# A change to a kernel

A Trainium2 kernel in raw Bass. Each change is traced through the code before it is run; then its result is given, and at the end why.

## The inputs

From the reference program:

~~~python
D_MODEL = 1024
BATCH = 1
SEQ = 512
DEPTH = 1
EPS = 1e-6
D_MIX = D_MODEL
GLA_HEADS = 4
GLA_DK = 64
GLA_DV = 128
GLA_WIDTH = GLA_HEADS * GLA_DV
GLA_QK_WIDTH = GLA_HEADS * GLA_DK
GLA_GATE_RANK = 16
GLA_GATE_NORMALIZER = 16.0
GLA_CHUNK = 64
SSD_HEADS = 8
SSD_HEAD_DIM = 64
SSD_WIDTH = SSD_HEADS * SSD_HEAD_DIM
SSD_GROUPS = 2
SSD_STATE = 64
SSD_CONV = 4
SSD_CHUNK = 128
SSD_BC_WIDTH = SSD_GROUPS * SSD_STATE
SSD_CONV_DIM = SSD_WIDTH + 2 * SSD_BC_WIDTH
IN_SIZES = (GLA_QK_WIDTH, GLA_QK_WIDTH, GLA_WIDTH, GLA_GATE_RANK, GLA_WIDTH,
            SSD_WIDTH, SSD_CONV_DIM, SSD_HEADS)
IN_TOTAL = (2 * GLA_QK_WIDTH + 2 * GLA_WIDTH + GLA_GATE_RANK
            + SSD_WIDTH + SSD_CONV_DIM + SSD_HEADS)
PEER_HEADS = 8
PEER_KEYS = 128
PEER_EXPERTS = PEER_KEYS * PEER_KEYS
PEER_TOPK = 16
PEER_DQ = 256
PEER_HALF = PEER_DQ // 2
PEER_BLOCK = 128
CHUNK = 64
D_CONV = 1024
CONV_WIDTH = 3
HEAD_DIM = 64
N_HEADS = 16
D_ATT = N_HEADS * HEAD_DIM
Q_BLOCK = 128
def setup_inputs(seed=0):
    out = dict(first_inputs(seed))
    for name, value in second_inputs(seed + 1).items():
        if name != "x":
            out[name + "_2"] = value
    return out
def setup_inputs(seed=0):
    import zlib
    import numpy as np
    out = dict(_drawn_inputs(seed))
    spreads = {}
    factors = {'conv_b_2': 4.179, 'norm_final_g_2': 2.887}
    for name, (base, spread) in spreads.items():
        noise = np.random.default_rng([zlib.crc32(name.encode()), seed]).standard_normal(out[name].shape)
        drawn = base * np.exp(spread * noise) if base else spread * noise
        out[name] = jnp.asarray(drawn.astype(out[name].dtype))
    for name, factor in factors.items():
        out[name] = (out[name] * factor).astype(out[name].dtype)
    return out
~~~

## The kernel

This version passes the check below. Parts that the changes do not touch are left out, as marked.

~~~python
from contextlib import ExitStack
import numpy as np
import concourse.bass as bass
from concourse import mybir
F32 = mybir.dt.float32
BF16 = mybir.dt.bfloat16
I32 = mybir.dt.int32
U32 = mybir.dt.uint32
ALU = mybir.AluOpType
ACT = mybir.ActivationFunctionType
AX_X = mybir.AxisListType.X
P = 128
T = 512
TB = T // P
D = 1024
KT = D // P
# ... lines 17 to 19 left out
GH, GDK, GDV, GC = 4, 64, 128, 64
# ... lines 21 to 31 left out
AH, ADH = 16, 64
EG, EPG, DE = 4, 8, 512
NE = EG * EPG
CAP = 64
PASSES = T // CAP
CW = 2048
RING = 4
# ... lines 39 to 51 left out
N_MOE = NE * 6
MOE_RING = 12
# ... lines 54 to 65 left out
C_MOE = C_WO2 + N_WO2
# ... lines 67 to 75 left out
SM_IN, SM_F, SM_R = 40, 16, EG + NE
O_IN, O_F, O_R = 0, KT * SM_IN, KT * (SM_IN + SM_F)
# ... lines 78 to 84 left out
GATE_ROW = TD
GATES = PK // 2 * P * 2 * GATE_ROW
ZERO_PARTS = 16
# ... lines 88 to 118 left out
def build_program(nc, w_all, x_in, cols_in, small_in, rows_in, out):
    ctx = ExitStack()
    with ctx:
        def sb(name, shape, dt=F32):
            return ctx.enter_context(nc.sbuf_tensor(name, shape, dt))
        def sem(name):
            return ctx.enter_context(nc.semaphore(name))
        w_st = sb("w_st", [P, RING, CW])
        w_hi = sb("w_hi", [P, RING, CW], BF16)
        w_lo = sb("w_lo", [P, RING, CW], BF16)
        res = sb("res", [P, TB, D])
# ... lines 130 to 135 left out
        ident = sb("ident", [P, P])
# ... lines 137 to 151 left out
        ps = ctx.enter_context(nc.psum_tensor("ps", [P, 8, 512], F32))
        def col(name, i=0, n=1):
            return cols[:, _cols[name] + i:_cols[name] + i + n]
        def view(at, *shape, dt=F32):
            n = int(np.prod(shape)) * (2 if dt == BF16 else 4) // 4
            assert at + n <= ARENA, (at, n)
            v = arena[:, at:at + n]
            if dt != F32:
                v = v.bitcast(dt)
            names = "abcd"[:len(shape)]
            return v.rearrange(f"p ({' '.join(names)}) -> p {' '.join(names)}",
                               **{c: s for c, s in zip(names, shape)}) if len(shape) > 1 else v
# ... lines 164 to 214 left out
        zeros = xn_flat[:, 3584:3584 + GATE_ROW]
# ... lines 216 to 272 left out
        xeT = view(6144, 2, 2, KT, CAP, dt=BF16)
# ... lines 274 to 276 left out
        hidT = view(o, DE // P, 2, CAP, dt=BF16); o += DE // P * CAP
        y_st = view(o, 2, D); o += 2 * D
        assert o <= TB * D
        y_g = view(0, TB, 2, D)
        o = TB * 2 * D
# ... lines 282 to 292 left out
        e_of = view(o, 2, TB); o += 2 * TB
        r_exp = view(o, TB, EG + 1); o += TB * (EG + 1)
        g_sum = view(o, TB); o += TB
        w_den = view(o, TB); o += TB
# ... lines 297 to 309 stand in the diff
        tok_e = view(o, 2, TB, NE); o += 2 * TB * NE
        n_rows = view(o, 1); o += 1
        n_rows_i = view(o, 1, dt=I32); o += 1
        row_i = view(o, NE + 1, dt=I32); o += NE + 1
        row_n = view(o, NE); o += NE
        tok_1 = view(o, TB); o += TB
        idx = view(o, 2, dt=I32); o += 2
        ARENA_SLOTS = 4
        after = o + ARENA_SLOTS * CW
        s_0 = view(after, TB, CAP, dt=BF16); after += TB * CAP // 2
        r_0 = view(after, TB); after += TB
# ... lines 321 to 332 stand in the diff
        r_inv = sb("r_inv", [P, 2])
        w_ld = [sem(f"w_ld{s}") for s in range(RING)]
        w_hi_done = sem("w_hi_done")
        w_lo_done = sem("w_lo_done")
# ... lines 337 to 342 left out
        res_done, ffn_ld = sem("res_done"), sem("ffn_ld")
# ... lines 344 to 372 left out
        g_zero, place_done = sem("g_zero"), sem("place_done")
# ... lines 374 to 381 left out
        rt_mm, rt_x, rt_e, rt_pick, rt_rank, rt_dest = (sem(n) for n in ("rt_mm", "rt_x", "rt_e", "rt_pick", "rt_rank", "rt_dest"))
# ... lines 383 to 386 left out
        moe_ld = w_ld + [sem(f"moe_ld{s}") for s in range(RING, MOE_RING // 2)]
        moe_mm = sem("moe_mm")
        sil_done, hid_mul, hid_hi, hid_lo, hid_tp = (sem(n) for n in ("sil_done", "hid_mul", "hid_hi", "hid_lo", "hid_tp"))
        y_low, y_out = sem("y_low"), sem("y_out")
# ... lines 391 to 396 stand in the diff
        F_QC = F_CONV + 2 * N_CONV
        F_AO = F_QC + 2 * N_QC
        f_of = lambda n: F_QC + 2 * (n - C_QC)
        G_P1, G_WOUT, G_V2, G_WO2 = 0, 3, 5, 7
# ... lines 401 to 419 left out
        PASS = N_MOE
        moe = lambda r, i, c: r * NE + 2 * i + c
        pairs_of = lambda r, i, c: r * (NE // 2) + i + c // 2
        def moe_loads(r, i, pair):
            before = C_MOE // RING if pair < RING else 0
            return 16 * (2 * (r * (PASS // MOE_RING) + i) + (before + 2))
        def wait(eng, semaphore, count):
            if not isinstance(count, int) or count > 0:
                eng.wait_ge(semaphore, count)
        def every_expert(first, step, last, looped=NE - 2):
            def one_pass(eng, r):
                first(r)
                with eng.Fori(0, looped // 2) as i:
                    for c in (1, 2):
                        step(r, i, c)
                last(r)
            return one_pass
        def more_passes(eng, one_pass, gather=None):
            eng.wait_ge(rt_dest, 1)
            with eng.If(eng.value_load(n_rows_i[0:1, 0:1], min_val=0, max_val=T) > CAP):
# ... lines 440 to 449 stand in the diff
            eng.dma_start(g_in[:, c % 2, :, :].rearrange("p j t -> p (j t)"), gate_rows[n]).then_inc(h_ld[c % 2], 16)
        NORMS = [(2, 0), (2, 1), (3, 0), (3, 1), (2, 2), (3, 2), (2, 3), (3, 3)]
        TURNED_AFTER = {(3, 1): 0, (2, 2): 1, (2, 3): 2, (3, 3): 3}
        norm_at = {n: 2 * TB + k + 1 for k, n in enumerate(NORMS)}
# ... lines 454 to 461 left out
        def _(sp):
            for tb in range(TB):
                sp.dma_start(res[:, tb, :], x_in[tb * P:(tb + 1) * P, :]).then_inc(x_ld[tb], 16)
            sp.dma_start(cols[:, :], cols_in).then_inc(cols_ld, 16)
            for n in range(RING):
                sp.dma_start(w_st[:, n, :], w_all[n]).then_inc(w_ld[n], 16)
                if n == 0:
                    sp.dma_start(small, small_in).then_inc(small_ld, 16)
            sp.dma_start(ffn_row[:, :], rows_in[4].rearrange("o (k p) -> p (o k)", p=P), allow_slow_non_contiguous=True).then_inc(ffn_ld, 16)
            with sp.Fori(1, C_MOE // RING) as i:
                for s in range(RING):
                    sp.wait_ge(w_lo_done, i * RING + (s + 1 - RING))
                    sp.dma_start(w_st[:, s, :], w_all[i * RING + s]).then_inc(w_ld[s], 16)
            def one_pass(eng, r):
                for s in range(MOE_RING):
                    if s < RING:
                        sp.wait_ge(w_lo_done, C_MOE + r * PASS + (s + 1 - RING))
                    elif not isinstance(r, int):
                        sp.wait_ge(w_lo_done, C_MOE + r * PASS + (s + 1 - MOE_RING))
                    elif s < RING + ARENA_SLOTS:
                        sp.wait_ge(mix_lo, KT)
                    elif s < MOE_RING - 2:
                        sp.wait_ge(rt_mm, 1)
                    else:
                        sp.wait_ge(pk_lo, TB)
                    sp.dma_start(moe_st[s], w_all[C_MOE + s]).then_inc(moe_ld[s // 2], 16)
                with sp.Fori(1, PASS // MOE_RING) as i:
                    for s in range(MOE_RING):
                        sp.wait_ge(w_lo_done, C_MOE + r * PASS + i * MOE_RING + (s + 1 - MOE_RING))
                        if s % 2 == 0:
# ... lines 492 to 499 stand in the diff
            sp.wait_ge(cols_ld, 16 * (1 + TB))
        @block.gpsimd
        def _(pool):
            def load_row(n):
                if n >= 2:
                    pool.wait_ge(row_used, n - 1)
                pool.dma_start(row[:, n % 2, :], rows_in[n].to_broadcast([P, D])).then_inc(row_ld[n % 2], 16)
            load_row(0)
            pool.memset(ident[:, :], 0.0)
# ... lines 509 to 513 left out
            pool.affine_select(out=ident[:, :], in_=ident[:, :], compare_op=ALU.not_equal, fill=1.0, base=0,
                               pattern=[[-1, P]], channel_multiplier=1)
            pool.affine_select(out=tri_le[:, :], in_=ones[:, :], compare_op=ALU.is_ge, fill=0.0, base=0,
# ... lines 517 to 519 left out
            pool.affine_select(out=neg_gt[:, :], in_=neg_gt[:, :], compare_op=ALU.is_ge, fill=NEG, base=0,
# ... lines 521 to 529 left out
            pool.tensor_copy(ident_b[:, :], ident[:, :]).then_inc(const_step, 1)
# ... lines 531 to 535 left out
                load_row(n)
            pool.wait_ge(tp_done, KT)
            pool.memset(zeros, 0.0).then_inc(const_step, 1)
            pool.wait_ge(const_step, 4)
            cells = gate_dram[0:GATES].rearrange("(p a x) -> p a x", p=P, x=GATE_ROW)
# ... lines 541 to 546 stand in the diff
            gate_cells = gate_dram.rearrange("(r o) -> r o", o=1)
# ... lines 548 to 554 stand in the diff
                    pool.wait_ge(u_out, 2 * n + 2 + (k % SPREAD_PER_CHUNK > 0))
                if k % (SLOTS // PARTS) == 0:
                    pool.wait_ge(place_done, k * PARTS // SLOTS + 1)
                spread(k // SLOTS + 1, k % SLOTS)
            acts = act_dram.rearrange("n p (t o) -> (n p t) o", o=1)
            values_in = w_all.rearrange("n p (j d) -> (n p j) d", j=2)
            def load_act(k):
                pool.indirect_dma_start(act_0[:, k:k + 1], None, acts,
                                        bass.IndirectOffsetOnAxis(ap=h_idx[:, k:k + 1], axis=0)).then_inc(act_ld[k // ROWS % 2], 16)
            def load_value(k):
                pool.indirect_dma_start(v_rows[k % ROWS], None, values_in,
                                        bass.IndirectOffsetOnAxis(ap=v_idx[:, k:k + 1], axis=0)).then_inc(row_in[k % ROWS], 16)
# ... lines 567 to 594 left out
            def gather(p, rows=idx):
                pool.indirect_dma_start(x_g[0:CAP, p, :, :].rearrange("p a d -> p (a d)"), None, x_dram,
                                        bass.IndirectOffsetOnAxis(ap=rows[0:CAP, p:p + 1], axis=0),
                                        bounds_check=T - 1, oob_is_err=False).then_inc(xe_ld[p], 16)
            def next_rows(i, c):
                pool.tensor_tensor(idx[0:CAP, c % 2:c % 2 + 1], row_i[0:CAP, bass.ds(2 * i + c, 1)], zero_i[0:CAP, 0:1], ALU.add)
            def gather_next(r, i, c):
                pool.wait_ge(xe_tp, 2 * moe(r, i, c) + 2)
# ... lines 603 to 605 left out
            def store(r, i, c):
                pool.wait_ge(y_out, moe(r, i, c) + 2)
                pool.dma_start(y_dram[moe(r, i, c)], y_st[0:CAP, c % 2, :]).then_inc(y_stored[c % 2], 16)
            pool.memset(row_i[:, NE:NE + 1], 0)
            def first(r):
                pool.wait_ge(rt_row, r + 1)
                if isinstance(r, int):
                    gather(1, row_i)
                else:
                    pool.tensor_tensor(idx[0:CAP, 0:2], row_i[0:CAP, 0:2], zero_i[0:CAP, :], ALU.add)
                    pool.drain()
                    gather(0)
                    gather(1)
# ... lines 619 to 621 left out
                if isinstance(r, int):
                    next_rows(0, 3)
                    gather(0)
                    pool.drain()
                else:
                    gather_next(r, 0, 2)
            def step(r, i, c):
                gather_next(r, i, c + 2)
# ... lines 630 to 646 stand in the diff
            def chunk(n):
                pe.wait_ge(w_lo_done, n + 1)
            def mm3(dst, l_hi, l_lo, r_hi, r_lo, start, stop):
                pe.matmul(dst, l_hi, r_hi, start=start, stop=False)
                pe.matmul(dst, l_hi, r_lo, start=False, stop=False)
                return pe.matmul(dst, l_lo, r_hi, start=False, stop=stop)
            def feature_tile(f, n, half, r_hi, r_lo, bank=None, cols=slice(0, T), done=True):
# ... lines 654 to 657 left out
                for kt in range(KT):
                    w = slice(half * D + kt * P, half * D + (kt + 1) * P)
                    last = mm3(dst, w_hi[:, n % RING, w], w_lo[:, n % RING, w], r_hi[:, kt, cols], r_lo[:, kt, cols],
                               kt == 0, kt == KT - 1)
                if done:
                    last.then_inc(ft_done, 1)
            def block_tiles(n, banks, l_hi, l_lo, tb, between=None):
                rows = slice(tb * P, (tb + 1) * P)
# ... lines 666 to 682 left out
            def token_tiles(n, bank, l_hi, l_lo, split=None, before=0, behind=None):
                for part in range(2):
# ... lines 685 to 687 left out
                    for tb in range(TB):
                        rows = slice(tb * P, (tb + 1) * P)
# ... lines 690 to 715 left out
            for m in range(2 * N_P1F):
                if m == 0:
                    for half in range(2):
                        pe.wait_ge(tp_lo, 4 * half + 4)
# ... lines 720 to 753 left out
            for hh in range(2):
                for c in range(NGC):
                    for j in range(2):
                        rows, t0 = slice(hh * GDK, (hh + 1) * GDK), c * GC
# ... lines 758 to 776 left out
            for j in range(2):
                for c in range(NGC):
                    rows = slice((c % 2) * GC, (c % 2 + 1) * GC)
# ... lines 780 to 786 left out
            def linear_outputs(tb):
# ... lines 788 to 790 left out
                for par in range(2):
                    rows, c = slice(par * GC, (par + 1) * GC), 2 * tb + par
# ... lines 793 to 800 left out
            def gate_rows_of(part, tb):
                rows = slice(tb * P, (tb + 1) * P)
# ... lines 803 to 866 left out
            def token_part(n, part):
                chunk(n + part)
                for tb in range(TB):
                    rows = slice(tb * P, (tb + 1) * P)
# ... lines 871 to 944 left out
            def values_of(c, tb, done=None):
                rows = slice((tb - 1) * P, tb * P)
# ... lines 947 to 979 left out
            turned = lambda blocks: pe.wait_ge(tp_lo, 3 * KT + 2 * blocks)
# ... lines 981 to 1010 left out
            def tile_between(j, step):
                tile, kt = (step // KT if j + 1 < AH // 2 else 2 + step // KT), step % KT
                n, half = (CHUNK_QK(j + 1) if tile < 2 else CHUNK_CO(j)), tile % 2
# ... lines 1014 to 1082 left out
            def turn_res(n):
                tb, half = n // 2, n % 2
                pe.wait_ge(tp_lo, 5 * KT + n - 1)
                pe.wait_ge(res_done, 2 * TB + tb + 1 if half else 2 * TB)
# ... lines 1087 to 1090 left out
            def router(tb):
                pe.wait_ge(small_done, 3)
                pe.wait_ge(tp_lo, 5 * KT + 2 * tb + 2)
                for kt in range(KT):
                    rows, w = slice(tb * P, (tb + 1) * P), slice(O_R + kt * SM_R, O_R + (kt + 1) * SM_R)
# ... lines 1096 to 1114 left out
            pe.drain().then_inc(moe_mm, RING)
# ... lines 1116 to 1140 left out
            def expert_rows(r, i, c):
                pe.wait_ge(xe_ld[c % 2], 16 * (pairs_of(r, i, c) + c % 2))
                wait(pe, xe_done, moe(r, i, c))
# ... lines 1144 to 1148 left out
            def expert_in(r, i, c, k, bank, within=None, behind=None):
                for part in range(2):
                    chunk(C_MOE + r * PASS + 12 * i + (k + part))
                    for j in range(4):
                        kt, w = part * 4 + j, slice(j * DE, (j + 1) * DE)
                        if within and kt == KT // 2:
                            pe.wait_ge(hid_mul, moe(r, i, c))
# ... lines 1156 to 1161 left out
                    last.then_inc(moe_mm, 1)
            def expert_gate(r, i, c, within=None):
                wait(pe, sil_done, moe(r, i, c))
                pe.wait_ge(xe_done, moe(r, i, c) + 1)
                expert_in(r, i, c, 6 * c - 2 if c else 0, 0, within)
            def expert_up(r, i, c, behind=None):
                wait(pe, hid_mul, moe(r, i, c))
# ... lines 1169 to 1180 left out
            def expert_down(r, i, c, k):
                pe.wait_ge(hid_lo, moe(r, i, c) + 1)
                pe.wait_ge(y_out, moe(r, i, c) + 1)
                for part in range(2):
                    chunk(C_MOE + r * PASS + 12 * i + (k + part))
                    for product in (down_both, down_rest) if part == 0 else (down_rest, down_both):
                        for j in range(2):
                            for half in range(2):
                                last = product(k, part, j, half)
                    last.then_inc(moe_mm, 1)
            def first(r):
                if isinstance(r, int):
                    expert_0_rows()
                pe.wait_ge(rt_tok, r + 1)
                for n in range(2 * TB):
                    last = pe.matmul(ps[0:CAP, 5, 0:NE], row_one[:, n // TB, n % TB, :], tok_e[:, n // TB, n % TB, :], start=n == 0, stop=n == 2 * TB - 1)
                last.then_inc(rt_sum, 1)
                if not isinstance(r, int):
# ... lines 1199 to 1201 left out
            def step(r, i, c, more=True):
                expert_gate(r, i, c, lambda: expert_hidden(r, i, c - 1))
                if more:
                    expert_rows(r, i, c + 1)
# ... lines 1206 to 1216 stand in the diff
        @block.scalar
        def _(act):
            split = [0]
            def hi(n, dst=None):
# ... lines 1221 to 1224 left out
                act.activation(dst, w_st[:, n % RING, :], ACT.Copy).then_inc(w_hi_done, 1)
            def ahead(n):
                while split[0] <= min(n + AHEAD, C_MOE - 1):
                    hi(split[0])
                    split[0] += 1
            def norm(use, tb, ready, count, src=None):
                act.wait_ge(ready, count)
                act.activation(xn[:, tb, :], res[:, tb, :] if src is None else src, ACT.Square, accum_out=ss[:, tb:tb + 1])
                act.drain()
                act.activation(sd[:, tb:tb + 1], ss[:, tb:tb + 1], ACT.Sqrt, scale=1.0 / D, bias=eps[:, :]).then_inc(sd_done, 1)
            def transposed(use, weight=None, dst=a_hi, blocks=range(TB), bank=0, banks=2):
                for n in range(2 * blocks[0], 2 * blocks[-1] + 2):
                    act.wait_ge(tp_done, KT * use + n + 1)
                    if weight is None:
                        act.activation(dst[:, (n % 2) * 4:(n % 2) * 4 + 4, (n // 2) * P:(n // 2 + 1) * P],
                                       ps[:, bank + n % banks, :].rearrange("p (k t) -> p k t", k=4), ACT.Copy).then_inc(tp_hi, 1)
                    else:
                        act.activation(dst[:, n, :], ps[:, bank + n % 2, :], ACT.Copy, scale=weight(n)).then_inc(tp_hi, 1)
# ... lines 1243 to 1252 left out
            act.activation(small_hi[:, 0:O_R], small[:, 0:O_R], ACT.Copy).then_inc(small_hi_done, 1)
# ... lines 1254 to 1256 left out
            for m in range(2 * N_P1F):
# ... lines 1258 to 1260 left out
                if m < 4:
                    act.activation(qk[:, m, :], bank, ACT.Copy, scale=GDK ** -0.5 if m < 2 else 1.0).then_inc(ft_out, 1)
                else:
                    act.activation(xbc[:, m - 4, 4:], bank, ACT.Copy).then_inc(ft_out, 1)
                if m == 2:
                    act.wait_ge(small_done, 2)
                    act.activation(small_hi[:, O_R:N_SPLIT], small[:, O_R:N_SPLIT], ACT.Copy).then_inc(small_hi_done, 1)
                if m == 0:
                    act.wait_ge(sm_done, SM_IN_AT)
                    act.activation(sm[0:SM_IN, :], ps[0:SM_IN, 2, :], ACT.Copy).then_inc(sm_out, 1)
# ... lines 1271 to 1285 left out
                if m == 5:
                    act.wait_ge(sm_done, SM_DTA)
                    act.activation(dta.rearrange("p t s h -> p (t s h)"), ps[:, 3, 0:TB * 2 * SH], ACT.Copy).then_inc(sm_out, 1)
# ... lines 1289 to 1297 left out
            def inner_rows(n):
                act.wait_ge(xt_tp, n + 1)
                dst = xt[:, n, :] if n < TB else bt.rearrange("p t n -> p (t n)")
                act.activation(dst, ps[:, 6 + n % 2, :], ACT.Copy).then_inc(xt_c, 1)
            def linear_norm(tb):
# ... lines 1303 to 1305 left out
                act.activation(o_s[:, tb % 2, :], ps[:, 4 + tb % 2, :], ACT.Copy).then_inc(gla_oc, 1)
# ... lines 1307 to 1311 left out
            for g in range(3):
                ahead(C_P1T + 2 * g)
                if g == 1:
                    for j in range(2):
                        act.wait_ge(gla_kt, j + 1)
                        act.activation(k_endT[:, j, :, :].rearrange("p t d -> p (t d)"), ps[:, 6 + j, :], ACT.Copy).then_inc(gla_ktc, 1)
# ... lines 1318 to 1323 left out
                    inner_rows(0)
                if g == 2:
                    for tb in range(TB):
                        linear_norm(tb)
# ... lines 1328 to 1334 stand in the diff
                        act.activation(xn[:, tb, (g - 1) * 512:g * 512], ps[:, tb, :], ACT.Silu).then_inc(tok_out, 1)
                    if g == 1:
                        for n in INNER_BEHIND.get((1, tb), ()):
                            inner_rows(n)
            def first_half_out(n):
                act.wait_ge(tp_done, KT + n + 1)
                act.activation(a_hi[:, n, :], ps[:, SIDE[n % 2], :], ACT.Copy, scale=col("gla_norm")).then_inc(tp_hi, 1)
# ... lines 1342 to 1351 left out
            for g in range(SG):
                last = act.activation(sc_s[:, :, g, :], ps[:, SCORE[g], :].rearrange("p (t l) -> p t l", t=TB), ACT.Copy)
# ... lines 1354 to 1374 left out
            for m in range(2 * N_QUERY):
                ahead(C_QUERY + m // 2)
                act.wait_ge(ft_done, F_QUERY + m + 1)
                act.activation(q_hi[:, m, :], ps[:, 4 + m % 4, :], ACT.Copy).then_inc(q_hi_done, 1)
            ahead(C_U - 1)
            act.drain().then_inc(u_out, 2)
            def hi_in_loop(c, arrived, done, count):
                s = (c + AHEAD) % RING
                act.wait_ge(w_ld[s], arrived)
                act.wait_ge(done, count)
                act.activation(w_hi[:, s, :], w_st[:, s, :], ACT.Copy).then_inc(w_hi_done, 1)
# ... lines 1386 to 1393 left out
            def products_hi(c):
                act.activation(h_hi[:, c % 2, :, :], h_f[:, c % 2, :, :], ACT.Copy).then_inc(h_hi_done, 1)
# ... lines 1396 to 1456 left out
            def conv_hi(j):
                act.wait_ge(cv_mul, j + 1)
                act.activation(c_hi[:, j, :], cv_s[:, j % 2, :], ACT.Copy).then_inc(cv_hi, 1)
            for j in range(KT):
                for a, dst in enumerate((cu_s, cc_s, cb_s)):
# ... lines 1462 to 1466 left out
                    act.activation(dst[:, j % 2, :], ps[:, 4 + m % 4, :], ACT.Copy).then_inc(ft_out, 1)
# ... lines 1468 to 1472 left out
            def copy_queries(j):
# ... lines 1474 to 1476 left out
                for hh in range(2):
                    rows = slice(hh * ADH, (hh + 1) * ADH)
# ... lines 1479 to 1491 left out
            def values_out(g):
                for tb in range(TB):
                    act.wait_ge(tok_done, TB * (G_V2 + g) + tb + 1)
                    act.activation(v_s[:, tb, g * 512:(g + 1) * 512], ps[:, 2 * g + tb, :], ACT.Copy).then_inc(tok_out, 1)
# ... lines 1496 to 1533 left out
            def mix_high(j):
                act.wait_ge(mix_done, j + 1)
                act.activation(m_split[:, j, 0, :], mix_s[:, j % 2, :], ACT.Copy).then_inc(mix_hi, 1)
# ... lines 1537 to 1548 left out
            def turned(n):
                act.wait_ge(tp_done, 5 * KT + n + 1)
                act.activation(a_hi[:, (n % 2) * 4:(n % 2) * 4 + 4, (n // 2) * P:(n // 2 + 1) * P],
                               ps[:, n % 2, :].rearrange("p (k t) -> p k t", k=4), ACT.Copy).then_inc(tp_hi, 1)
# ... lines 1553 to 1559 left out
            act.activation(xn[:, TB - 1, :], res[:, TB - 1, :], ACT.Copy, scale=rstd[:, TB - 1:TB]).then_inc(xn_done, 1)
            def hi_of(r, i, k):
                s = k % RING
                pair = k % MOE_RING // 2
                act.wait_ge(moe_ld[pair], moe_loads(r, i + k // MOE_RING, pair))
                act.wait_ge(moe_mm, r * PASS + 12 * i + (k + 1))
                act.activation(w_hi[:, s, :], moe_st[k % MOE_RING], ACT.Copy).then_inc(w_hi_done, 1)
            def rows_0_out():
                for half in range(2):
                    act.wait_ge(xe_tp, 4 + half + 1)
# ... lines 1570 to 1572 left out
            def rows_out(r, i, c):
                act.wait_ge(xe_tp, 2 * moe(r, i, c) + 6)
                act.activation(xeT[:, c % 2, :, :, :].rearrange("p a k t -> p a (k t)"), ps[:, 6:8, 0:KT * CAP], ACT.Copy).then_inc(xe_done, 1)
            def silu(r, i, c, k):
                wait(act, hid_mul, moe(r, i, c))
                act.wait_ge(moe_mm, r * PASS + 12 * i + (k + 2 + RING))
                act.activation(sil[0:CAP, :], ps[0:CAP, 0, :], ACT.Silu).then_inc(sil_done, 1)
            def hidden_hi(r, i, c):
                act.wait_ge(hid_tp, moe(r, i, c) + 1)
                act.activation(hidT[:, :, 0, :], ps[:, 4, 0:DE // P * CAP].rearrange("p (f t) -> p f t", t=CAP), ACT.Copy).then_inc(hid_hi, 1)
            def outputs(r, i, c, k):
                act.wait_ge(moe_mm, r * PASS + 12 * i + (k + 2 + RING))
                act.wait_ge(y_stored[c % 2], 16 * (pairs_of(r, i, c) + 1))
                act.activation(y_st[0:CAP, c % 2, :].rearrange("p (b n) -> p b n", b=2), ps[CAP:2 * CAP, 2:4, :], ACT.Copy).then_inc(y_low, 1)
            def first(r):
# ... lines 1588 to 1591 left out
                else:
# ... lines 1593 to 1595 left out
                    act.drain().then_inc(y_out, 1)
# ... lines 1597 to 1603 left out
            def step(r, i, c, more=True):
# ... lines 1605 to 1611 left out
                    rows_out(r, i, c + 1)
                hi_of(r, i, k + 6)
                outputs(r, i, c - 1, k + 2)
                hi_of(r, i, k + 7)
# ... lines 1616 to 1624 stand in the diff
            one_pass(act, 0)
            more_passes(act, one_pass)
            for tb in range(TB):
                norm(5, tb, res_done, 3 * TB + tb + 1)
        @block.vector
        def _(dve):
            split = [0]
            def lo(n):
# ... lines 1633 to 1636 left out
                dve.tensor_tensor(lo_n, w_st[:, n % RING, :], hi_n, ALU.subtract).then_inc(w_lo_done, 1)
            def ahead(n):
                while split[0] <= min(n + AHEAD, C_MOE - 1):
                    lo(split[0])
                    split[0] += 1
            def normalise(use, tb, dst=xn, done=xn_done, src=None, at=None):
                dve.wait_ge(sd_done, at or TB * use + tb + 1)
                dve.reciprocal(rstd[:, tb:tb + 1], sd[:, tb:tb + 1])
                dve.drain()
                if tb == 0:
                    dve.wait_ge(row_ld[use % 2], 16 * (use // 2 + 1))
                dve.scalar_tensor_tensor(dst[:, tb, :], res[:, tb, :] if src is None else src, rstd[:, tb:tb + 1], row[:, use % 2, :], ALU.mult, ALU.mult).then_inc(done, 1)
                if tb == TB - 1:
                    dve.drain().then_inc(row_used, 1)
# ... lines 1651 to 1667 left out
            for half in range(2):
                rows = slice(half * GC, (half + 1) * GC)
# ... lines 1670 to 1674 left out
            for m in range(2 * N_P1F):
                ahead(C_P1F + m // 2)
                if m == 0:
                    dve.wait_ge(ffn_ld, 16)
                    routed = small[:, O_R:N_SPLIT].rearrange("p (k n) -> p k n", k=KT)
                    dve.tensor_tensor(routed, routed, ffn_row[:, :].unsqueeze(2).to_broadcast([P, KT, SM_R]), ALU.mult).then_inc(small_done, 1)
# ... lines 1681 to 1722 left out
            for hh in range(2):
                dve.wait_ge(gla_att, hh + 1)
                dve.tensor_tensor(att_s[:, hh, :, :], ps[:, 4 + hh, :].rearrange("p (c i) -> p c i", i=GC),
                                  mask64[:, :].unsqueeze(1).to_broadcast([P, 8, GC]), ALU.mult).then_inc(gla_attc, 1)
# ... lines 1727 to 1771 left out
            def weights(tb):
                for g in range(SG):
# ... lines 1774 to 1776 left out
                    dve.tensor_tensor((w_s, w_s2)[tb % 2][:, g, :].rearrange("p (j l) -> p j l", j=SJ), l_s[:, g, :].rearrange("p (j l) -> p j l", j=SJ),
                                      sc_s[:, tb, g, :].unsqueeze(1).to_broadcast([P, SJ, P]), ALU.mult).then_inc(ssd_W, 1)
# ... lines 1779 to 2074 left out
            def low_queries(j):
                dve.wait_ge(qk_hi, 2 * j + 1)
                for hh in range(2):
                    rows, others = (slice(n * ADH, (n + 1) * ADH) for n in (hh, 1 - hh))
                    last = dve.scalar_tensor_tensor(q_s[others, j % 2, hh, :], ps[rows, 6, :], ADH ** -0.5, q_s[rows, j % 2, hh, :], ALU.mult, ALU.subtract)
                last.then_inc(qk_out, 1)
            def low_keys(j):
                dve.wait_ge(qk_hi, 2 * j + 2)
                for hh in range(2):
                    rows = slice(hh * ADH, (hh + 1) * ADH)
# ... lines 2085 to 2144 left out
            def turned(n):
# ... lines 2146 to 2148 left out
            def add_half(g, tb):
                dve.wait_ge(tok_done, TB * (G_WO2 + g) + tb + 1)
                s = slice(g * 512, (g + 1) * 512)
                dve.tensor_tensor(res[:, tb, s], res[:, tb, s], ps[:, 4 * g + tb, :], ALU.add).then_inc(res_done, 1)
# ... lines 2153 to 2171 left out
            def rows_of_pass(r):
# ... lines 2173 to 2178 left out
                dve.tensor_tensor(tok_e.rearrange("p s t e -> p (s t) e"), e_one.rearrange("p s t e -> p (s t) e"),
                                  tok_now.rearrange("p s t -> p (s t)").unsqueeze(2).to_broadcast([P, 2 * TB, NE]), ALU.mult).then_inc(rt_tok, 1)
            def lo_of(r, i, k):
                s = k % RING
                dve.wait_ge(w_hi_done, r * PASS + 12 * i + (C_MOE + k + 1))
                dve.tensor_tensor(w_lo[:, s, :], moe_st[k % MOE_RING], w_hi[:, s, :], ALU.subtract).then_inc(w_lo_done, 1)
# ... lines 2185 to 2224 left out
            dve.tensor_tensor(s_0, r_0.unsqueeze(2).to_broadcast([P, TB, CAP]), iota_f[:, 1:CAP + 1].unsqueeze(1).to_broadcast([P, TB, CAP]),
                              ALU.is_equal).then_inc(rt_pick, 1)
# ... lines 2227 to 2229 left out
            for s in range(2):
                dve.tensor_tensor(e_rank[:, s, :, :], e_one[:, s, :, :], up_to, ALU.mult)
            dve.drain()
            dve.tensor_reduce(rank_f, e_rank, AX_X, ALU.add)
# ... lines 2234 to 2236 left out
            dve.tensor_scalar(blk_u[:, 0, :, :], rank_u, CAP.bit_length() - 1, None, ALU.logical_shift_right)
            dve.tensor_scalar(blk_u[:, 1, :, :], rank_u, CAP - 1, None, ALU.bitwise_and)
            dve.drain()
            dve.tensor_copy(blk_f, blk_u)
            dve.memset(now, 0.0)
            dve.drain()
            dve.tensor_tensor(row_one.rearrange("p s t c -> p (s t) c"), blk_f[:, 1, :, :].rearrange("p s t -> p (s t)").unsqueeze(2).to_broadcast([P, 2 * TB, CAP]),
                              iota_f[:, 0:CAP].unsqueeze(1).to_broadcast([P, 2 * TB, CAP]), ALU.is_equal)
            rows_of_pass(0)
            dve.tensor_tensor(r_exp, r_exp, rstd[:, 0:TB].unsqueeze(2).to_broadcast([P, TB, EG + 1]), ALU.mult).then_inc(rt_x, 1)
            lo_of(0, 0, 0)
            def late_routing():
                dve.tensor_copy(g_num, g_idx[:, :, 0])
                for s in range(2):
                    dve.tensor_copy(e_num[:, s, :], e_idx[:, :, s])
                dve.drain()
                for s in range(2):
                    dve.scalar_tensor_tensor(e_of[:, s, :], g_num, float(EPG), e_num[:, s, :], ALU.mult, ALU.add)
# ... lines 2255 to 2265 stand in the diff
                dve.scalar_tensor_tensor(w_den, r_exp[:, :, EG], 1.0, g_sum, ALU.add, ALU.mult)
                dve.drain()
# ... lines 2268 to 2273 stand in the diff
                dve.tensor_tensor(y, ps[0:CAP, 2:4, :], y, ALU.add).then_inc(y_out, 1)
            def hidden(r, i, c, k):
                dve.wait_ge(sil_done, moe(r, i, c) + 1)
                dve.wait_ge(moe_mm, r * PASS + 12 * i + (k + 2 + RING))
                dve.tensor_tensor(hid_f[0:CAP, :], sil[0:CAP, :], ps[0:CAP, 1, :], ALU.mult).then_inc(hid_mul, 1)
            def hidden_lo(r, i, c):
                dve.wait_ge(hid_hi, moe(r, i, c) + 1)
                dve.tensor_tensor(hidT[:, :, 1, :], ps[:, 4, 0:DE // P * CAP].rearrange("p (f t) -> p f t", t=CAP), hidT[:, :, 0, :], ALU.subtract).then_inc(hid_lo, 1)
            def first(r):
                if not isinstance(r, int):
                    rows_of_pass(r)
                dve.wait_ge(rt_sum, r + 1)
                dve.tensor_scalar(row_n[0:CAP, :], ps[0:CAP, 5, 0:NE], 0.0, float(NO_ROW), ALU.is_equal, ALU.mult)
                dve.drain()
                dve.scalar_tensor_tensor(row_i[0:CAP, 0:NE], ps[0:CAP, 5, 0:NE], -1.0, row_n[0:CAP, :], ALU.add, ALU.add).then_inc(rt_row, 1)
                if not isinstance(r, int):
# ... lines 2290 to 2292 left out
                if isinstance(r, int):
# ... lines 2294 to 2299 left out
            def step(r, i, c, more=True):
# ... lines 2301 to 2304 left out
                lo_of(r, i, k + 5)
                lo_of(r, i, k + 6)
                outputs_add(r, i, c - 1)
                if more:
# ... lines 2309 to 2331 stand in the diff
def _pairs(tiles):
    n = tiles.shape[0] // 2
    return tiles.reshape(n, 2, P, -1).transpose(0, 2, 1, 3).reshape(n, P, CW)
def _tokens(w):
# ... lines 2336 to 2339 left out
def _rows(v, at=0):
    out = np.zeros((P, 1), np.float32)
    out[at:at + v.shape[0], 0] = v
    return out
def lay_out(a):
    w_in = a["w_in"][0]
    ends = np.cumsum([GQK, GQK, GW, GRANK, GW, SW, XBC, SH])
    q, k, v, rank, gate, z, xbc, dt = np.split(w_in, ends[:-1], axis=1)
# ... lines 2348 to 2404 left out
~~~

## The check

Each version is built for the chip and then run in the instruction-level simulator with its race detector on. The run must end, and the outputs must be finite and agree with the reference within bounds. A version can fail by a data race, a semaphore race, a deadlock, NaN or inf, wrong values, a read of memory that it has not written, or a refusal by the build. The simulator fills memory that was never written with NaN and refuses most reads of bytes that still belong to an earlier tile.

## Change 1, to the kernel above

~~~diff
--- before.py
+++ after.py
@@ -297,13 +297,17 @@
         w_tok = view(o, 2, TB); o += 2 * TB
         e_one = view(o, 2, TB, NE); o += 2 * TB * NE
         e_any = view(o, TB, NE, dt=BF16); o += TB * NE // 2
-        e_rank = view(o, 2, TB, NE); o += 2 * TB * NE
+        e_rank = view(o, 2, TB, NE); e_second = view(o, TB, CAP); o += 2 * TB * NE
         rank_f = view(o, 2, TB); o += 2 * TB
         rank_u = view(o, 2, TB, dt=U32); o += 2 * TB
         blk_u = view(o, 2, 2, TB, dt=U32); o += 4 * TB
         blk_f = view(o, 2, 2, TB); o += 4 * TB
         e_blk = view(o, 2, TB); o += 2 * TB
-        to_y = view(o, 2, TB, dt=I32); o += 2 * TB
+        to_y = view(o, 2, 2, TB, dt=I32); o += 4 * TB
+        to_f = view(o, 2, TB); o += 2 * TB
+        to_on = view(o, 2, 2, TB); o += 4 * TB
+        sel_on = view(o, 2, TB); o += 2 * TB
+        sel_c = view(o, 2, TB, 2); o += 4 * TB
         row_one = view(o, 2, TB, CAP); o += 2 * TB * CAP
         now = view(o, 1); o += 1
         tok_now = view(o, 2, TB); o += 2 * TB
@@ -321,12 +325,17 @@
         e_eq = view(after, 2, TB, EPG); after += 2 * TB * EPG
         e_two = view(after, TB, EPG); after += TB * EPG
         tri_b = view(after, P, dt=BF16); after += P // 2
-        ones_b = view(after, P, dt=BF16)
+        ones_b = view(after, P, dt=BF16); after += P // 2
+        sel_w = view(after, TB, 2, CAP); sel_t = view(after, TB, P); after += TB * P
         moe_st = ([w_st[:, s, :] for s in range(RING)] + [view(o + s * CW, CW) for s in range(ARENA_SLOTS)]
                   + [v[:, :, :].rearrange("p k t -> p (k t)").bitcast(F32) for v in (a_hi, a_lo)]
                   + [xn_flat[:, s * CW:(s + 1) * CW] for s in range(2)])
         x_dram = nc.dram_tensor("x_dram", (T, 2 * D), BF16, kind="Internal").ap()
-        y_dram = nc.dram_tensor("y_dram", (PASSES * NE, CAP, D), F32, kind="Internal").ap()
+        y_dram = nc.dram_tensor("y_dram", (PASSES * NE + 1, CAP, D), F32, kind="Internal").ap()
+        y_rows = y_dram.rearrange("q r d -> (q r) d")
+        zero_row = PASSES * NE * CAP
+        y_first = w_st[:, :, :].rearrange("p t (s d) -> p t s d", s=2)
+        sum_banks = lambda tb: ps[:, (0, 4, 6, 2)[tb]:(0, 4, 6, 2)[tb] + 2, :]
         row = sb("row", [P, 2, D])
         n_max = sb("n_max", [P, 3])
         r_sum = sb("r_sum", [P, 4])
@@ -391,6 +400,7 @@
         y_stored = [sem(f"y_stored{p}") for p in range(2)]
         yg_ld = [sem(f"yg_ld{tb}") for tb in range(TB)]
         end_done = sem("end_done")
+        sel_done, sum_mm = sem("sel_done"), sem("sum_mm")
         F_P1 = 0
         F_QUERY = F_P1 + 2 * N_P1F
         F_CONV = F_QUERY + 2 * N_QUERY
@@ -440,10 +450,7 @@
                 with eng.Fori(1, PASSES) as r:
                     one_pass(eng, r)
                 if gather:
-                    gather(PASSES)
-            if gather:
-                with eng.Else():
-                    gather(1)
+                    gather()
         def load_experts(eng, i, c):
             n = i * 8 + c
             eng.dma_start(ga_in[:, c % 2, :, :], act_dram[n].rearrange("p (j t) -> p j t", j=2)[:, :, P:T]).then_inc(h_ld[c % 2], 16)
@@ -492,8 +499,11 @@
                             pair = (s // 2 - 2) % (MOE_RING // 2)
                             sp.wait_ge(moe_ld[pair], moe_loads(r, i if s >= 4 else i - 1, pair))
                         sp.dma_start(moe_st[s], w_all[C_MOE + i * MOE_RING + s]).then_inc(moe_ld[s // 2], 16)
+            def later_pass(eng, r):
+                sp.wait_ge(rt_dest, 2)
+                one_pass(eng, r)
             one_pass(sp, 0)
-            more_passes(sp, one_pass)
+            more_passes(sp, later_pass)
             for tb in range(TB):
                 sp.wait_ge(end_done, tb + 1)
                 sp.dma_start(out[tb * P:(tb + 1) * P, :], xn[:, tb, :]).then_inc(cols_ld, 16)
@@ -541,6 +551,7 @@
             for part in range(ZERO_PARTS):
                 pool.dma_start(cells[:, part * ZEROS:(part + 1) * ZEROS, :],
                                zeros.unsqueeze(1).to_broadcast([P, ZEROS, GATE_ROW])).then_inc(g_zero, 16)
+            pool.dma_start(y_rows[zero_row].rearrange("(p x) -> p x", x=P), zeros[0:KT, 0:P]).then_inc(g_zero, 16)
             load_row(3)
             for r in range(2):
                 pool.dma_start(first_st[:, r, :], cols_in[:, 0:4]).then_inc(y_stored[r], 16)
@@ -548,7 +559,7 @@
             def spread(b, j):
                 pool.indirect_dma_start(gate_cells, bass.IndirectOffsetOnAxis(ap=place[:, b - 1, j:j + 1], axis=0),
                                         shared[:, b - 1, j:j + 1], None).then_inc(g_spread[b - 1], 16)
-            pool.wait_ge(g_zero, 16 * ZERO_PARTS)
+            pool.wait_ge(g_zero, 16 * (ZERO_PARTS + 1))
             for k in range((TB - 1) * SLOTS):
                 if k % SPREAD_PER_CHUNK in (0, SPREAD_PER_CHUNK // 2):
                     n = SPREAD_FROM + k // SPREAD_PER_CHUNK
@@ -630,17 +641,27 @@
                 store(r, i, c - 1)
             def last(r):
                 step(r, 0, NE - 3)
-                for e in range(NE - 3, NE):
+                store(r, 0, NE - 3)
+                if isinstance(r, int):
+                    pool.wait_ge(rt_dest, 1)
+                    for p in range(2):
+                        pool.wait_ge(y_stored[p], 16 * (NE // 2))
+                    pool.wait_ge(w_lo_done, C_MOE + PASS - MOE_RING + RING)
+                    for tb in range(TB):
+                        for s in range(2):
+                            pool.indirect_dma_start(y_first[:, tb, s, :], None, y_rows,
+                                                    bass.IndirectOffsetOnAxis(ap=to_y[:, 0, s, tb:tb + 1], axis=0)).then_inc(yg_ld[tb], 16)
+                for e in range(NE - 2, NE):
                     store(r, 0, e)
                 for p in range(2):
                     pool.wait_ge(y_stored[p], 16 * (pairs_of(r, 0, NE) + 1))
             one_pass = every_expert(first, step, last, NE - 4)
             one_pass(pool, 0)
-            def gather_outputs(passes):
+            def gather_outputs():
                 for tb in range(TB):
                     for s in range(2):
-                        pool.indirect_dma_start(y_g[:, tb, s, :], None, y_dram[0:passes * NE].rearrange("q r d -> (q r) d"),
-                                                bass.IndirectOffsetOnAxis(ap=to_y[:, s, tb:tb + 1], axis=0)).then_inc(yg_ld[tb], 16)
+                        pool.indirect_dma_start(y_g[:, tb, s, :], None, y_rows,
+                                                bass.IndirectOffsetOnAxis(ap=to_y[:, 1, s, tb:tb + 1], axis=0)).then_inc(yg_ld[tb], 16)
             more_passes(pool, one_pass, gather_outputs)
         @block.tensor
         def _(pe):
@@ -1206,11 +1227,23 @@
                 expert_down(r, i, c - 1, 6 * c)
                 expert_up(r, i, c)
             def last(r):
+                if isinstance(r, int):
+                    pe.wait_ge(rt_dest, 1)
+                    for tb in range(TB):
+                        turned = pe.transpose(ps[:, 5, tb * P:(tb + 1) * P], sel_w[:, tb, :, :].rearrange("p x c -> p (x c)"), ident[:, :])
+                    turned.then_inc(sum_mm, 1)
                 step(r, 0, NE - 1, more=False)
                 pe.wait_ge(hid_mul, moe(r, 0, NE - 1) + 1)
                 pe.matmul(ps[:, 6, 0:CAP], ident_b[0:CAP, 0:P], ident_b[0:CAP, 0:CAP], start=True, stop=True)
                 expert_hidden(r, 0, NE - 1)
                 expert_down(r, 0, NE - 1, 6 * NE - 2)
+                if isinstance(r, int):
+                    pe.wait_ge(sel_done, 1)
+                    pe.wait_ge(y_out, moe(r, 0, NE - 1) + 2)
+                    for tb in range(TB):
+                        for half in range(2):
+                            product = pe.matmul(sum_banks(tb)[:, half, :], sel_t[:, tb, :], y_st[:, 0, half * 512:(half + 1) * 512], start=True, stop=True)
+                        product.then_inc(sum_mm, 1)
             one_pass = every_expert(first, step, last)
             one_pass(pe, 0)
             more_passes(pe, one_pass)
@@ -1328,7 +1361,7 @@
                 for tb in range(TB):
                     act.wait_ge(tok_done, TB * (G_P1 + g) + tb + 1)
                     if (g, tb) == (2, TB - 1):
-                        act.wait_ge(g_zero, 16 * ZERO_PARTS)
+                        act.wait_ge(g_zero, 16 * (ZERO_PARTS + 1))
                     if g == 0:
                         act.activation(vT[:, tb, :], ps[:, tb, :], ACT.Copy).then_inc(tok_out, 1)
                     else:
@@ -1616,9 +1649,16 @@
                 if more:
                     hi_of(r, i, k + 8)
             def last(r):
+                if isinstance(r, int):
+                    act.wait_ge(sum_mm, 1)
+                    act.activation(sel_t.rearrange("p t c -> p (t c)"), ps[:, 5, :], ACT.Copy).then_inc(sel_done, 1)
                 step(r, 0, NE - 1, more=False)
                 hidden_hi(r, 0, NE - 1)
-                outputs(r, 0, NE - 1, PASS - 2)
+                if isinstance(r, int):
+                    act.wait_ge(moe_mm, r * PASS + PASS + RING)
+                    act.activation(y_st[CAP:2 * CAP, 0, :].rearrange("p (b n) -> p b n", b=2), ps[0:CAP, 2:4, :], ACT.Copy).then_inc(y_low, 1)
+                else:
+                    outputs(r, 0, NE - 1, PASS - 2)
             one_pass = every_expert(first, step, last)
             for k in range(AHEAD):
                 hi_of(0, 0, k)
@@ -2255,11 +2295,16 @@
                 dve.drain()
                 dve.scalar_tensor_tensor(e_blk, blk_f[:, 0, :, :], float(NE), e_of, ALU.mult, ALU.add)
                 dve.drain()
-                dve.scalar_tensor_tensor(to_y, e_blk, float(CAP), blk_f[:, 1, :, :], ALU.mult, ALU.add)
+                dve.scalar_tensor_tensor(to_f, e_blk, float(CAP), blk_f[:, 1, :, :], ALU.mult, ALU.add)
+                dve.tensor_scalar(to_on[:, 0, :, :], e_blk, NE - 2.5, None, ALU.is_le)
+                dve.tensor_scalar(to_on[:, 1, :, :], e_blk, NE - 0.5, None, ALU.is_ge)
+                dve.drain()
+                for part in range(2):
+                    dve.scalar_tensor_tensor(to_on[:, part, :, :], to_f, -float(zero_row), to_on[:, part, :, :], ALU.add, ALU.mult)
+                dve.drain()
+                dve.tensor_scalar(to_y, to_on, float(zero_row), None, ALU.add)
                 dve.wait_ge(rt_all, 1)
                 dve.tensor_reduce(n_rows, ps[:, 4, 0:NE], AX_X, ALU.max)
-                dve.drain()
-                dve.tensor_copy(n_rows_i, n_rows).then_inc(rt_dest, 1)
                 dve.wait_ge(rt_e, 1)
                 dve.tensor_reduce(g_sum, r_exp[:, :, 0:EG], AX_X, ALU.add)
                 dve.drain()
@@ -2268,6 +2313,21 @@
                 dve.reciprocal(w_tok[:, 0, :], w_den)
                 dve.drain()
                 dve.tensor_tensor(w_tok[:, 1, :], w_tok[:, 0, :], r_exp[:, :, EG], ALU.mult)
+                dve.drain()
+                dve.scalar_tensor_tensor(sel_on, blk_f[:, 0, :, :], 0.0, w_tok, ALU.is_equal, ALU.mult)
+                dve.drain()
+                dve.tensor_tensor(sel_c.rearrange("p s t x -> p (s t) x"), e_one.rearrange("p s t e -> p (s t) e")[:, :, NE - 2:NE],
+                                  sel_on.rearrange("p s t -> p (s t)").unsqueeze(2).to_broadcast([P, 2 * TB, 2]), ALU.mult)
+                dve.drain()
+                spread = lambda s, x: sel_c[:, s, :, x:x + 1].to_broadcast([P, TB, CAP])
+                second = e_second
+                for x in range(2):
+                    dve.tensor_tensor(sel_w[:, :, x, :], row_one[:, 0, :, :], spread(0, x), ALU.mult)
+                    dve.tensor_tensor(second, row_one[:, 1, :, :], spread(1, x), ALU.mult)
+                    dve.drain()
+                    dve.tensor_tensor(sel_w[:, :, x, :], sel_w[:, :, x, :], second, ALU.add)
+                    dve.drain()
+                dve.tensor_copy(n_rows_i, n_rows).then_inc(rt_dest, 1)
             def outputs_add(r, i, c):
                 dve.wait_ge(y_low, moe(r, i, c) + 1)
                 y = y_st[0:CAP, c % 2, :].rearrange("p (b n) -> p b n", b=2)
@@ -2309,23 +2369,44 @@
                     lo_of(r, i, k + 7)
                 hidden(r, i, c, k + 4)
                 lo_of(r, i, k + 8 if more else k + 7)
+            def add_rows(rows, tb, count):
+                dve.wait_ge(yg_ld[tb], count)
+                dve.scalar_tensor_tensor(res[:, tb, :], rows[:, tb, 0, :], w_tok[:, 0, tb:tb + 1], res[:, tb, :], ALU.mult, ALU.add)
+                dve.drain()
+                return dve.scalar_tensor_tensor(res[:, tb, :], rows[:, tb, 1, :], w_tok[:, 1, tb:tb + 1], res[:, tb, :], ALU.mult, ALU.add)
+            def add_sums(tb):
+                dve.wait_ge(sum_mm, tb + 2)
+                both = res[:, tb, :].rearrange("p (b n) -> p b n", b=2)
+                return dve.tensor_tensor(both, both, sum_banks(tb), ALU.add)
             def last(r):
                 step(r, 0, NE - 1, more=False)
                 hidden_lo(r, 0, NE - 1)
-                outputs_add(r, 0, NE - 1)
+                if isinstance(r, int):
+                    for tb in range(2):
+                        add_rows(y_first, tb, 32)
+                    dve.wait_ge(y_low, moe(r, 0, NE - 1) + 1)
+                    y = y_st[CAP:2 * CAP, 0, :].rearrange("p (b n) -> p b n", b=2)
+                    dve.tensor_tensor(y, ps[CAP:2 * CAP, 2:4, :], y, ALU.add).then_inc(y_out, 1)
+                    for tb in range(2, TB):
+                        rows_added = add_rows(y_first, tb, 32)
+                    rows_added.then_inc(rt_dest, 1)
+                else:
+                    outputs_add(r, 0, NE - 1)
             one_pass = every_expert(first, step, last)
             one_pass(dve, 0)
-            more_passes(dve, one_pass)
+            with dve.If(dve.value_load(n_rows_i[0:1, 0:1], min_val=0, max_val=T) > CAP):
+                for tb in range(TB):
+                    add_sums(tb)
+                dve.drain()
+                with dve.Fori(1, PASSES) as r:
+                    one_pass(dve, r)
+                for tb in range(TB):
+                    add_rows(y_g, tb, 64).then_inc(res_done, 1)
+            with dve.Else():
+                for tb in range(TB):
+                    add_sums(tb).then_inc(res_done, 1)
             for tb in range(TB):
-                dve.wait_ge(yg_ld[tb], 32)
-                for s in range(2):
-                    last = dve.scalar_tensor_tensor(res[:, tb, :], y_g[:, tb, s, :], w_tok[:, s, tb:tb + 1], res[:, tb, :], ALU.mult, ALU.add)
-                    if s == 0:
-                        dve.drain()
-                last.then_inc(res_done, 1)
-                if tb:
-                    normalise(5, tb - 1, done=end_done)
-            normalise(5, TB - 1, done=end_done)
+                normalise(5, tb, done=end_done)
 def _features(w):
     n = w.shape[1] // P
     return w.reshape(KT, P, n, P).transpose(2, 1, 0, 3).reshape(n, P, D)
~~~

### Trace

1. Hunks in order.
- Views: `e_second` aliases `e_rank`. `to_y` is doubled. `to_f`, `to_on`, `sel_on`, `sel_c` are new. `sel_w` and `sel_t` share 512 words after `ones_b`. `y_dram` gains one block, with `y_rows`, `zero_row`, `y_first` on `w_st`, and `sum_banks`.
- Semaphores `sel_done` and `sum_mm` are new. `more_passes` loses its Else.
- SP waits `rt_dest` 2 in later passes.
- Pool writes the zero row (`g_zero` 272), and gathers first-pass rows before storing experts 30 and 31.
- PE adds four transposes (bank 5) and eight sum matmuls. ACT copies `sel_t`, and expert 31's half goes to `y_st[64:128, 0]`.
- DVE builds the indices and selectors, adds gathered rows in `last(0)`, then adds the sums inside If/Else.

2. Is the index arithmetic right? `zero_row` = 8·32·64 = 16384, and `y_rows` has 16448 rows. `e_blk` ≤ 29.5 selects pass 0, experts 0..29. `e_blk` ≥ 31.5 selects later passes. Anything else gives (to_f − 16384)·0 + 16384, the zero row. Experts 30 and 31 of pass 0 fall to the selectors. All values are exact in fp32, so every choice is counted once.

3. Zero row: `zeros[0:KT, 0:P]` is 8×128 = 1024 elements, matching D. `g_zero` reaches 16·17 = 272. Pool and the ACT wait before the last half of `xn[:,3]` both use 272. Other waits on it, if any, are not printed.

4. Pool's gather: after `store(r,0,NE-3)` each `y_stored` holds one initial 16 plus 15 stores, 256 = `16 * (NE // 2)`. That requires every increment. Is `w_st` free? Slots 0..3 last hold chunks 180..183, and the wait is C_MOE+192−12+4 = C_MOE+184, exactly after the low split of 183. The low split itself waited for the high split.

5. Does that order block anything? DVE's step 30 (k=178) does `lo_of` 183 before `outputs_add` of 29, so neither needs store 30. `outputs` of 30 needs `y_stored[0]` at 256, already reached by experts up to 28. DVE then waits `yg_ld` 32, two gathers. No cycle.

6. The gather names all of `y_rows` while stores 30 and 31 follow, unordered. The selected rows never include blocks 30 or 31, nor unwritten later passes, so actual bytes are disjoint. Earlier `spread` scatters over the whole of `gate_cells` likewise run together on the Pool queue, which makes a whole-operand reading by the detector less likely. It is not excluded, since the old gather narrowed its source to `passes*NE`.

7. Expert 31: ACT copies `ps[0:64, 2:4]` to partitions 64..127 of slot 0, and DVE adds `ps[64:128, 2:4]`. Both halves are summed and the starts are legal. Pool's store 31 writes stale expert 29 data to `y_dram[31]`, but by step 2 no index selects that block. It keeps `y_stored[1]` at 272 for pass 1.

8. Selectors: x=0 is expert 30, rows 0..63; x=1 is expert 31, rows 64..127. The transpose gives K = (x c), M = tokens, matching `y_st[:, 0, ...]`. `sel_t` overwrites `sel_w` only after `sum_mm` 1. `e_second` holds 256 words, the same as `e_rank`, whose reduction is finished.

9. PSUM: banks 0 and 1 are free by `hid_mul` 32, 4 by `hid_lo` 32, 5 by `sel_done`, 6 and 7 by `xe_done`, 2 and 3 by `y_out` 33. Sums raise `sum_mm` to 2..5 and DVE waits `tb + 2`. In later passes PE first waits `rt_tok` 2, issued after DVE's sums. Closed.

10. `value_load` on DVE lost its `rt_dest` wait. The copy into `n_rows_i` is followed by PE's `rt_dest` wait, ACT's `sum_mm` wait, `y_low`, then DVE's `y_low` wait. That chain orders it.

11. SP reloads `w_st` only after `rt_dest` 2, raised by the last row add. In-order issue with the drain inside `add_rows` covers the earlier reads.

12. Is `res` ordered between row adds and sum adds? For tb 0 and 1, `y_out` to PE to `sum_mm` orders them. For tb 2 the drain inside `add_rows(3)` follows. For tb 3 the second `scalar_tensor_tensor` writes `res[:, 3, :]`, increments `rt_dest`, and then come the load, the branch, `add_sums(0..2)` and `add_sums(3)`, which reads and writes `res[:, 3, :]`. No drain stands between, and DVE does not wait `rt_dest`. `sum_mm` 5 derives only from `y_out` 33, raised before `add_rows(2)`. So the read after write has no ordering edge in either branch.

13. Does that matter? The Trainium skill's Vector engine page says a same-engine read after write is not safe through the pipeline flush and wants a semaphore; one intervening DVE op also removed it in measurement. Three full-width adds intervene, so wrong bytes are unlikely, but a detector built on edges sees none. The printed code otherwise orders its dependent Vector pairs by a drain or a semaphore chain, with a drain even inside `add_rows`.

14. Unused rows of `y_st` now meet zero weights. If `x_g` rows skipped by the bounds check hold NaN patterns, 0·NaN would spread. The view of `x_g` is among lines left out, so this stays open. Arena room cannot be totalled either.

15. Weighing: counts, banks and indices close. The undrained `res[:, TB-1, :]` pair is the one printed gap and holds on every schedule. Next come the broad gather beside stores and the unused `y_st` rows. A data race report is the forecast, with real doubt, since intervening adds may satisfy the detector.

Verdict before the run: it fails with a data race (chance of passing: 47 in 100).

### Result

The version failed with a data race.

~~~text
RaceCondition: Single-core race (core 0)
READ(res) without proper synchronization with prior op WRITE(res) which is DVE instruction #2591, but this READ is only synchronized with DVE instructions through #2590.
Prior Instruction I-19798 : DVE TensorScalarPtr out=[dt.float32@res_set+3072:[[4096, 128], [1, 1024]]] in=[dt.float32@w_st_set+7168:[[8192, 128], [1, 1024]], dt.float32@arena_set+8583:[[19712, 128], [1, 1]], dt.float32@res_set+3072:[[4096, 128], [1, 1024]]] op0=AluOpType.mult reverse0=False op1=AluOpType.add reverse1=False apply_transpose=False is_tensor_scalar_addr=False is_scalar_tensor_tensor=True is_tensor_tensor_scan=False negate_second_output=False  update:S[rt_dest]++1
Current Instruction I-20025 : DVE TensorTensor wait:S[sum_mm]>=5 out=[dt.float32@res_set+3072:[[4096, 128], [1, 1024]]] in=[dt.float32@res_set+3072:[[4096, 128], [1, 1024]], dt.float32@ps_set+1024:[[4096, 128], [1, 1024]]] op=AluOpType.add  update:S[res_done]++1
~~~

## Trying a fix

Step 12 found this. #2591 is the last operation of `add_rows(y_first, 3, 32)`, the write of `res` at +3072 that raises `rt_dest`. The read is `add_sums(3)`, whose `sum_mm` wait of 5 does not cover that write. A drain after the write, before the `If`, serves both branches.

~~~diff
--- before.py
+++ after.py
@@ -2391,4 +2391,5 @@
                         rows_added = add_rows(y_first, tb, 32)
                     rows_added.then_inc(rt_dest, 1)
+                    dve.drain()
                 else:
                     outputs_add(r, 0, NE - 1)
~~~

The drain follows the last row add and precedes every sum add, in the same way that the drain inside `add_rows` already orders its two operations on `res`. It adds no semaphore count, no space and no wait on another engine, so no deadlock can come of it. What remains is a fault that the race hid: the unused rows of `y_st` under zero weights, or a wrong value in the selectors. Chance of passing: 84 in 100.

The patched version passed the check.

The run confirms that one drain between the last row add and the sum adds closes the race, and that no fault was hidden behind it on the path that ran. That path was the Else branch, since only its sum add raises `res_done`; that the same drain serves the If branch rests on reading. The patched version was not run on a chip. The patch cures the fault and keeps the whole change.

## Why change 1 failed

A Vector instruction that reads another's output needs an edge from that write's completion, even on one queue. The rule comes from the message, and the Vector engine page of the Trainium skill likewise says that the pipeline flush does not make a same-engine read after write safe.

On a chip harm is unlikely. The same page measured that one intervening Vector instruction removes the stale read, and here `add_sums(0)` to `add_sums(2)` stand between. That is a measurement rather than a guarantee, and is not run for this kernel.

The old code had no such pair: each first write of `res` in the output loop was followed by `if s == 0: dve.drain()`.

The trace in hindsight. The verdict before the run was right, and step 12 decided it. Recounted and agreeing: 16448 rows, `g_zero` 272, `y_stored` 256, C_MOE+184, `y_out` 33. Step 13's doubt is settled: the checker does not count the intervening adds as an edge. Step 6 left the gather over all of `y_rows` open, beside the stores of experts 30 and 31. The patched version keeps both lines as they were and passed, so the checker accepts them here. Step 14 rested on left-out lines about `x_g`; the patched version changes nothing there, and its outputs were finite and within bounds in the simulator.

To carry over. When one accumulation into a buffer is split into two phases on the Vector engine, check the last write of the first phase against its read in the second: a semaphore from another engine helps only if its chain starts at that write's completion or later. Where none does, a drain between the two gives the edge, as in the patch.
